# A change to a kernel

A Trainium2 kernel in raw Bass. Each change is traced through the code before it is run; then its result is given, and at the end why.

## The inputs

From the reference program:

~~~python
D_MODEL = 1024
BATCH = 1
SEQ = 256
DEPTH = 2
PLE_DIM = 256
D_FF = 2816
LN_EPS = 1e-5
DEEPNORM_ALPHA = (2 * DEPTH) ** 0.25
DEEPNORM_BETA = (8 * DEPTH) ** -0.25
MACARON_W = 0.5
RW_HEADS = 8
RW_HEAD = 64
RW_WIDTH = RW_HEADS * RW_HEAD
RW_DECAY_LORA = 64
RW_AAA_LORA = 64
RW_GATE_LORA = 160
RW_GN_EPS = 1e-5 * RW_HEAD
GLA_HEADS = 4
GLA_DK = 64
GLA_DV = 128
GLA_GATE_LORA = 16
GLA_GATE_NORM = 16.0
GLA_CHUNK = 64
GDN_HEADS = 4
GDN_DK = 128
GDN_DV = 128
GDN_CONV = 4
GDN_CHUNK = 64
HEAD_NORM_EPS = 1e-6
L2_EPS = 1e-6
N_BRANCH = 3
BRANCH_WIDTH = 512
RW_SPLITS = (RW_WIDTH, RW_WIDTH, RW_WIDTH, RW_DECAY_LORA, RW_AAA_LORA, RW_GATE_LORA)
GLA_SPLITS = (GLA_HEADS * GLA_DK, GLA_HEADS * GLA_DK, GLA_HEADS * GLA_DV, GLA_GATE_LORA, GLA_HEADS * GLA_DV)
GDN_QKV = GDN_HEADS * (2 * GDN_DK + GDN_DV)
GDN_SPLITS = (GDN_QKV, GDN_HEADS, GDN_HEADS, GDN_HEADS * GDN_DV)
RW_IN = sum(RW_SPLITS)
D_IN = sum(GROUP_SPLITS)
GRID_W = 64
CTX_LEN = 256
N_MIXERS = 2
def setup_inputs(seed=0):
    out = dict(first_inputs(seed))
    for name, value in second_inputs(seed + 1).items():
        if name != "x":
            out[name + "_2"] = value
    return out
def setup_inputs(seed=0):
    import zlib
    import numpy as np
    out = dict(_drawn_inputs(seed))
    spreads = {}
    factors = {'rw_w2': 8.0,
     'rw_a0': 8.0,
     'rw_a2': 3.638,
     'rw_k_k': 8.0,
     'rw_k_a': 8.0,
     'rw_r_k': 3.361,
     'rw_gn_g': 8.0,
     'rw_gn_b': 8.0,
     'gla_gk_w2': 8.0,
     'gla_norm_g': 8.0,
     'gdn_a_log': 3.57,
     'gdn_norm_g': 8.0,
     'ctx_2': 2.802,
     'norm_mix_w_2': 3.761,
     'attn_q_norm_2': 8.0,
     'attn_k_norm_2': 8.0,
     'hgrn_out_norm_2': 6.819,
     'norm_ffn_w_2': 3.311}
    for name, (base, spread) in spreads.items():
        noise = np.random.default_rng([zlib.crc32(name.encode()), seed]).standard_normal(out[name].shape)
        drawn = base * np.exp(spread * noise) if base else spread * noise
        out[name] = jnp.asarray(drawn.astype(out[name].dtype))
    for name, factor in factors.items():
        out[name] = (out[name] * factor).astype(out[name].dtype)
    return out
~~~

## The kernel

This version passes the check below. Parts that the changes do not touch are left out, as marked.

~~~python
from contextlib import ExitStack
import numpy as np
import concourse.bass as bass
from concourse import mybir
F32 = mybir.dt.float32
U32 = mybir.dt.uint32
ACT = mybir.ActivationFunctionType
ALU = mybir.AluOpType
AX = mybir.AxisListType
P = 128
D = 1024
KT = D // P
SEQ = 256
CTX = 256
DEPTH = 2
D_FF = 2816
FT = D_FF // P
# ... lines 18 to 21 left out
RING = 3
# ... lines 23 to 31 left out
        self.wait_ge, self.sem_inc = eng.wait_ge, eng.sem_inc
    def up(self, sem, n=1):
        self.raised[sem.name] = self.raised.get(sem.name, 0) + n
        return n
    def sent(self, sem):
        return self.raised[sem.name]
    def due(self, sem, n=1):
        self.seen[sem.name] = self.seen.get(sem.name, 0) + n
        return self.seen[sem.name]
class Banks:
    def __init__(self, banks, filled, freed):
        self.banks, self.filled, self.freed = banks, filled, freed
        self.opened = self.taken = 0
    def next_free(self):
        return self.opened + 1
    def free_bank(self):
        self.opened += 1
        return self.banks[(self.opened - 1) % len(self.banks)]
    def next_filled(self):
        return self.taken + 1
    def filled_bank(self):
        self.taken += 1
        return self.banks[(self.taken - 1) % len(self.banks)]
def constants():
    p, f = np.arange(P)[:, None], np.arange(P)[None, :]
    same = p // C == f // C
    parts = {"ident": p == f, "ones": np.ones((P, P)), "half_ones": same,
# ... lines 59 to 65 left out
    tok = np.arange(SEQ)
    pos = np.stack([tok // GRID_W, tok % GRID_W], 1).astype(np.float32)
    freq = np.float32(ROPE_THETA) ** (-(np.arange(AXIS_DIM // 2, dtype=np.float32) * np.float32(2.0) / np.float32(AXIS_DIM)))
# ... lines 69 to 75 stand in the diff
        cols.append(m.astype(np.float32))
        n += m.shape[1]
    at["causal2"] = (at["strictU"][0], 2 * P)
# ... lines 79 to 81 left out
def two_blocks(nc, a, out):
    ctx = ExitStack()
    with ctx:
        def sb(name, shape, dt=F32):
            return ctx.enter_context(nc.sbuf_tensor(name, shape, dt))
        def sem(name):
            return ctx.enter_context(nc.semaphore(name))
# ... lines 89 to 94 left out
        ada_ready = sem("ada_ready")
# ... lines 96 to 104 left out
        cols_free = sem("cols_free")
# ... lines 106 to 112 left out
        ctx_landed = sem("ctx_landed")
        ddecay_ready = sem("ddecay_ready")
        decay_ready = sem("decay_ready")
        diag_ready = sem("diag_ready")
# ... lines 117 to 123 left out
        dve_step = sem("dve_step")
# ... lines 125 to 143 left out
        lb_exp_ready = sem("lb_exp_ready")
        lb_max_ready = sem("lb_max_ready")
        lb_rows_landed = sem("lb_rows_landed")
# ... lines 147 to 202 left out
        xT_ready = sem("xT_ready")
        x_landed = sem("x_landed")
# ... lines 205 to 210 stand in the diff
        to_dve = Banks(psum[:4], dve_bank_filled, dve_bank_freed)
        to_act = Banks(psum[4:], act_bank_filled, act_bank_freed)
        ring = sb("ring", [P, RING, 8, 512])
        xtok = sb("xtok", [P, 2, D])
        ctok = sb("ctok", [P, 2, D])
        xT = sb("xT", [P, KT, 512])
        lnp = sb("lnp", [P, 2, D])
        cst = sb("cst", [P, CST_COLS])
        def const(name):
            off, n = CST_AT[name]
            return cst[:, off:off + n]
        ident, ones, half_ones, head_sel = const("ident"), const("ones"), const("half_ones"), const("head_sel")
# ... lines 223 to 225 left out
        rows = sb("rows", [P, P])
# ... lines 227 to 229 left out
        gnp = sb("gnp", [P, 2, 512])
# ... lines 231 to 237 stand in the diff
        arena_cols = (nc.sbuf_bytes_remaining - 64) // 4
        arena_cols -= arena_cols % 16
        arena = sb("arena", [P, arena_cols])
        def at(off, *shape):
            n = int(np.prod(shape))
            assert off + n <= arena_cols, (off, shape, arena_cols)
            v = arena[:, off:off + n]
            if len(shape) == 2:
                v = v.rearrange("p (a b) -> p a b", a=shape[0])
            if len(shape) == 3:
                v = v.rearrange("p (a b c) -> p a b c", a=shape[0], b=shape[1])
            if len(shape) == 4:
                v = v.rearrange("p (a b c d) -> p a b c d", a=shape[0], b=shape[1], c=shape[2])
            return v
        hid = arena[:, 0:FT * 512]
        silu_buf = at(FT * 512, 2, 512)
        block = ctx.enter_context(nc.Block())
# ... lines 255 to 273 left out
            def ffn(w_gate, g0, w_up, u0, w_down, modulation=None, marks=()):
                for b in range(FT // 2):
                    if b in marks:
                        modulation(1)
                    load((0, 0, k_rows(w_gate, g0 + 256 * b, 256)), (0, 256, k_rows(w_up, u0 + 256 * b, 256)))
                for half in range(2):
                    for k0 in range(0, FT, 8):
                        load((0, 0, k_rows(w_down, 512 * half, 512)[:, k0:min(k0 + 8, FT)]))
# ... lines 282 to 291 left out
        def first_loads(load, wide, ffn):
            ada = iter([(n // 12, n % 12 * 512) for n in range(DEPTH * 6 * D // 512)])
            def modulation(n):
                for _ in range(n):
# ... lines 296 to 303 stand in the diff
                wide(W[l], GLA0 + 1040, 512)
# ... lines 305 to 307 left out
                for n in range(3):
# ... lines 309 to 320 stand in the diff
                self.blocks = self.ada = 0
                self.to_release = 0
                self.landed = {}
            def mm(self, o, lhsT, rhs, start=True, stop=True):
                return self.e.matmul(o, lhsT, rhs, start=start, stop=stop, skip_group_check=True)
            def turn(self, o, x, n=P):
                return self.e.transpose(o, x, ident[0:n, 0:n])
            def release(self, mm):
                if self.to_release:
                    self.to_release -= 1
                    mm.then_inc(block_used, 1)
            def block(self, parts=1):
                n = self.blocks % RING
                self.landed[n] = self.landed.get(n, 0) + 16 * parts
                self.wait_ge(block_landed[n], self.landed[n])
                self.blocks += 1
                return ring[:, n]
            def used(self):
                self.to_release += 1
        def pe_program(eng):
            pe = Tensor(eng)
            pe.sem_inc(block_used, pe.up(block_used, RING))
# ... lines 343 to 359 stand in the diff
            for g in range(0, len(widths), per):
                pe.wait_ge(banks.freed, banks.next_free())
                bank = banks.free_bank()
                mine = widths[g:g + per]
                for j, w in enumerate(mine):
                    for k in range(KT):
# ... lines 366 to 369 left out
                        if j == len(mine) - 1 and k == KT - 1:
                            mm.then_inc(banks.filled, 1)
                    c0 += w
        def pe_tok(pe, blk, banks, c0, w, lhs, tts=(0, 1), K=KT, start=True, last=True, opened=None):
            if opened is None:
                opened = []
                for _ in tts:
                    pe.wait_ge(banks.freed, banks.next_free())
                    opened.append(banks.free_bank())
            for tt, bank in zip(tts, opened):
                for k in range(K):
                    mm = pe.mm(bank[:, 0:w], lhs(k, tt), blk[:, k, c0:c0 + w], start and k == 0, last and k == K - 1)
                    if k == 0:
                        pe.release(mm)
                    if last and k == K - 1:
                        mm.then_inc(banks.filled, 1)
            return opened
        def x_lhs(k, tt):
# ... lines 388 to 394 stand in the diff
                between(b)
                blk = pe.block(2)
                if T == SEQ:
                    pe_T(pe, blk, to_act, 0, [P, P], T)
                    pe_T(pe, blk, to_dve, 256, [P, P], T)
                else:
                    for j in range(2):
# ... lines 402 to 409 stand in the diff
                    blk = pe.block()
                    lhs = hid_lhs(T)
                    opened = pe_tok(pe, blk, to_dve, 0, 512, lambda k, tt: lhs(k0 + k, tt), tts, n, k0 == 0,
                                    k0 + n == FT, opened)
                    pe.used()
        def act_turn_x(act, tts):
# ... lines 416 to 424 left out
            act.sem_inc(xT_ready, act.up(xT_ready))
        def act_ffn(act, T, between=None):
            for g in range(FT * T // 512):
                if between:
                    between(g)
                act.wait_ge(to_act.filled, to_act.next_filled())
                bank = to_act.filled_bank()
                act.wait_ge(silu_used, act.due(silu_used))
                ins = act.e.activation(silu_buf[:, act.silus % 2], bank[:], ACT.Silu)
                ins.then_inc(to_act.freed, act.up(to_act.freed))
                act.wait_ge(to_act.freed, act.sent(to_act.freed))
                act.sem_inc(silu_ready, act.up(silu_ready))
                act.silus += 1
        def dve_ffn(dve, T, gate_rows=None):
# ... lines 439 to 452 left out
        def dve_residual_norm(dve, scale, gated=None):
# ... lines 454 to 487 left out
        def dve_ln_rows(dve, gain):
            v = nc.vector
            for tt in range(2):
# ... lines 491 to 496 left out
                ins = v.scalar_tensor_tensor(out=x, in0=lnp[:, 1], scalar=gain, in1=x, op0=ALU.mult, op1=ALU.add)
# ... lines 498 to 506 stand in the diff
                dve.wait_ge(x_turned, dve.due(x_turned))
# ... lines 508 to 510 left out
        def act_std(act, n=2):
            for _ in range(n):
                act.wait_ge(var_ready, act.due(var_ready))
                act.e.activation(small[:, 3:4], small[:, 2:3], ACT.Sqrt).then_inc(std_ready, act.up(std_ready))
                act.wait_ge(std_ready, act.sent(std_ready))
        def act_prepare_sqrt(act):
# ... lines 517 to 558 stand in the diff
# ... lines 559 to 1278 left out
        def act_levels(act, F, scale, forward=True, late_unit=None):
# ... lines 1280 to 1887 left out
        def dve_ple(dve):
            v = nc.vector
            def gated(half, tt, x):
                dve.wait_ge(ple_ready, dve.due(ple_ready))
                ins = v.tensor_tensor(p_gate[:, half, tt], p_gate[:, half, tt], p_proj[:, half, tt], ALU.mult)
                ins.then_inc(dve_step, dve.up(dve_step))
                dve.wait_ge(dve_step, dve.sent(dve_step))
                v.tensor_tensor(x, x, p_gate[:, half, tt], ALU.add).then_inc(dve_step, dve.up(dve_step))
                dve.wait_ge(dve_step, dve.sent(dve_step))
            return gated
        HID = FT * 512 + 1024
        xn = at(HID, 2, 2, D)
        MIX_W, FFN_W, ADA_B = 0, 16, 32
        mod = modp[:, 0:DEPTH * 96].rearrange("p (l a s) -> p l a s", l=DEPTH, s=2)
        Amod = modp[:, 208:272].rearrange("p (l w k s) -> p l w k s", l=DEPTH, w=2, k=KT)
        lbc = modp[:, 272:304]
        lb, omlb = lbc[:, 0:8], lbc[:, 8:16]
# ... lines 1905 to 1947 stand in the diff
        def act_ada_turn(act):
# ... lines 1949 to 1955 stand in the diff
# ... lines 1956 to 1986 left out
        def pe_norm_mod(pe, streams):
            for s in streams:
                pe.wait_ge(xn_ready, pe.due(xn_ready))
                for q in range(4):
                    pe.wait_ge(to_act.freed, to_act.next_free())
                    bank = to_act.free_bank()
                    for j in range(2):
                        for tt in range(2):
                            kt = 2 * q + j
                            o = j * SEQ + tt * P
                            mm = pe.turn(bank[:, o:o + P], xn[:, s, tt, kt * P:(kt + 1) * P])
                            if j and tt:
                                mm.then_inc(to_act.filled, 1)
        def act_norm_mod(act, l, which, streams):
            act_prepare_sqrt(act)
            for s in streams:
                for tt in range(2):
# ... lines 2004 to 2009 stand in the diff
                    bank = to_act.filled_bank()
                    for j in range(2):
                        kt = 2 * q + j
# ... lines 2013 to 2021 left out
            act.sem_inc(xT_ready, act.up(xT_ready))
# ... lines 2023 to 2043 left out
        def dve_norm_mod(dve, streams):
            for s in streams:
                for tt in range(2):
                    for half in range(2):
                        dve_half_stats(dve, stream_tok[s][:, tt, 512 * half:512 * half + 512], 2 * s + tt, half)
# ... lines 2049 to 2075 stand in the diff
                c_ = slice(half * 512, (half + 1) * 512)
                for s in streams:
                    for tt in range(2):
# ... lines 2079 to 2086 left out
                        dve_half_stats(dve, x, 2 * s + tt, half)
# ... lines 2088 to 2094 stand in the diff
        qk_tok = t(4, QKH * 64)
        av_tok = t(4, 256)
        kz = t(8, P)
# ... lines 2098 to 2101 left out
        asq = at(t.o, QKH * 64)
# ... lines 2103 to 2126 stand in the diff
                            o = (4 * q + k) * P
                            mm = pe.turn(bank[:, k * P:(k + 1) * P], src[:, o:o + P])
# ... lines 2129 to 2195 left out
        def attention_units():
# ... lines 2197 to 2204 stand in the diff
                        ins = e.copy(qk_tok[:, tt, half * 512:(half + 1) * 512], bank[:])
# ... lines 2206 to 2209 left out
                    e.copy(qk_tok[:, tt, 1024:1280], bank[:, 0:256]).then_inc(act_step, act.up(act_step))
                    act.wait_ge(act_step, act.sent(act_step))
# ... lines 2212 to 2228 stand in the diff
            act.sem_inc(qkT_ready, act.up(qkT_ready))
# ... lines 2230 to 2271 left out
        def dve_attention(dve):
            v = nc.vector
            v.memset(kz[:], 0.0).then_inc(dve_step, dve.up(dve_step))
# ... lines 2275 to 2281 stand in the diff
                v.tensor_tensor(sq3, x, x, ALU.mult).then_inc(dve_step, dve.up(dve_step))
# ... lines 2283 to 2300 left out
                if tt < 2:
# ... lines 2302 to 2318 left out
                    v.tensor_tensor(x1, tmp(0), tmp(1), ALU.subtract).then_inc(dve_step, dve.up(dve_step))
# ... lines 2320 to 2326 stand in the diff
                    ins = v.tensor_copy(kzv[:, :, par, 64 * par:64 * par + 64], x[:, 16:20])
# ... lines 2328 to 2332 left out
            banks = list(score_banks)
# ... lines 2334 to 2392 left out
        hQ = u(KT * SEQ)
# ... lines 2394 to 2398 left out
        hk = [[ctok[:].rearrange("p a b -> p (a b)").rearrange("p (k t) -> p k t", k=KT),
               hgate.rearrange("p a b -> p (a b)").rearrange("p (k t) -> p k t", k=KT)],
# ... lines 2401 to 2407 stand in the diff
            return x.rearrange("p k t -> p (k t)")
        def pe_hgrn(pe):
            pe.wait_ge(xT_ready, pe.due(xT_ready))
# ... lines 2411 to 2595 left out
        def dve_hgrn(dve):
# ... lines 2597 to 2713 left out
            for tt in range(2):
# ... lines 2715 to 2717 left out
                v.tensor_tensor(y, y, lnp[:, 1], ALU.mult).then_inc(dve_step, dve.up(dve_step))
# ... lines 2719 to 2723 left out
        def second_loads(load, wide, ffn):
# ... lines 2725 to 2728 left out
            for c0 in (2 * D, 4 * D, 0, 3 * D, D):
# ... lines 2730 to 2736 stand in the diff
            mm = pe.turn(bank[:, 0:P], rows[:])
            mm.then_inc(to_dve.filled, 1)
# ... lines 2739 to 2747 stand in the diff
            pe_norm_mod(pe, (0, 1))
            pe_hgrn(pe)
# ... lines 2750 to 2760 stand in the diff
            act_norm_mod(act, 1, 0, (0, 1))
# ... lines 2762 to 2766 left out
        def dve_parameters(dve):
            v = nc.vector
            dve.wait_ge(to_dve.filled, to_dve.next_filled())
# ... lines 2770 to 2776 stand in the diff
                v.tensor_tensor(mod[:, l], mod[:, l], b, ALU.add).then_inc(dve_step, dve.up(dve_step))
# ... lines 2778 to 2786 left out
            v.tensor_copy(lbc[:, 0:16], bank[:, 0:16]).then_inc(to_dve.freed, dve.up(to_dve.freed))
            dve.wait_ge(to_dve.freed, dve.sent(to_dve.freed))
            m_ = lbc[:, 16:24]
            v.tensor_tensor(m_, lbc[:, 0:8], lbc[:, 8:16], ALU.max).then_inc(dve_step, dve.up(dve_step))
            dve.wait_ge(dve_step, dve.sent(dve_step))
            v.tensor_tensor(lbc[:, 0:8], lbc[:, 0:8], m_, ALU.subtract).then_inc(dve_step, dve.up(dve_step))
            dve.wait_ge(dve_step, dve.sent(dve_step))
            ins = v.tensor_tensor(lbc[:, 8:16], lbc[:, 8:16], m_, ALU.subtract)
            ins.then_inc(lb_max_ready, dve.up(lb_max_ready))
            dve.wait_ge(lb_max_ready, dve.sent(lb_max_ready))
            dve.wait_ge(lb_exp_ready, dve.due(lb_exp_ready))
            v.tensor_tensor(m_, lbc[:, 0:8], lbc[:, 8:16], ALU.add).then_inc(dve_step, dve.up(dve_step))
# ... lines 2799 to 2801 left out
            v.tensor_tensor(lbc[:, 24:32], lbc[:, 0:8], m_, ALU.mult).then_inc(dve_step, dve.up(dve_step))
            dve.wait_ge(dve_step, dve.sent(dve_step))
            v.tensor_tensor(lbc[:, 16:24], lbc[:, 8:16], m_, ALU.mult).then_inc(dve_step, dve.up(dve_step))
# ... lines 2805 to 2808 left out
            v.tensor_tensor(lb, lbc[:, 16:24], lbc[:, 24:32], ALU.subtract).then_inc(dve_step, dve.up(dve_step))
            dve.wait_ge(dve_step, dve.sent(dve_step))
            v.tensor_scalar(omlb, lb, -1.0, 1.0, ALU.mult, ALU.add).then_inc(dve_step, dve.up(dve_step))
# ... lines 2812 to 2820 stand in the diff
# ... lines 2821 to 2825 left out
            for tt in range(2):
                dve_rstd(dve, tt)
                ins = v.scalar_tensor_tensor(out=xtok[:, tt], in0=xtok[:, tt], scalar=small[:, 4:5], in1=lnp[:, 1],
# ... lines 2829 to 2835 stand in the diff
            e.dma_start(rows[16:32, :], a["norm_ffn_w_2"].rearrange("l (r p) -> (l r) p", p=P)).then_inc(rows2_landed, 16)
# ... lines 2837 to 2847 stand in the diff
            e.dma_start(cst[:, LVL0:LVL0 + 3 * P], a["cst"][:, LVL0:LVL0 + 3 * P]).then_inc(lvl_landed, 16)
            pool.wait_ge(lnp_free, pool.due(lnp_free))
            e.dma_start(lnp[:, 1], a["hgrn_out_norm_2"][0:1, :].broadcast_to([P, D])).then_inc(out_norm_landed, 16)
            pool.wait_ge(out_norm_used, pool.due(out_norm_used))
            e.dma_start(lnp[:, 1], a["final_norm_w_2"].rearrange("(a n) -> a n", a=1).broadcast_to([P, D])
# ... lines 2853 to 2896 stand in the diff
            dve.sem_inc(x_ready, dve.up(x_ready))
# ... lines 2898 to 2909 stand in the diff
            def ln(l, n):
                for j, w in enumerate((a["ln_g"], a["ln_b"])):
                    e.dma_start(lnp[:, j], w[l, n:n + 1, :].broadcast_to([P, D])).then_inc(ln_landed, 16)
            for l in range(DEPTH):
# ... lines 2914 to 2917 left out
                for n in range(1, 4):
                    if n > 1:
# ... lines 2920 to 2925 stand in the diff
            sp_program(eng)
        @block.tensor
        def _(eng):
            pe_program(eng)
        @block.scalar
        def _(eng):
# ... lines 2932 to 2970 left out
~~~

## The check

Each version is built for the chip and then run in the instruction-level simulator with its race detector on. The run must end, and the outputs must be finite and agree with the reference within bounds. A version can fail by a data race, a semaphore race, a deadlock, NaN or inf, wrong values, a read of memory that it has not written, or a refusal by the build. The simulator fills memory that was never written with NaN and refuses most reads of bytes that still belong to an earlier tile.

## Change 1, to the kernel above

~~~diff
--- before.py
+++ after.py
@@ -69,7 +69,6 @@
     ang = (pos[:, :, None] * freq).astype(np.float32)
     table = np.stack([np.cos(ang), np.sin(ang)], 1).reshape(SEQ // P, P, 2 * AXIS_DIM)
     parts["rope"] = table.transpose(1, 0, 2).reshape(P, -1)
-    parts["pair_sel"] = p % 32 == np.arange(2)[None, :]
     at, cols, n = {}, [], 0
     for name, m in parts.items():
         at[name] = (n, m.shape[1])
@@ -205,6 +204,7 @@
         x_ready = sem("x_ready")
         x_rows_ready = sem("x_rows_ready")
         x_turned = sem("x_turned")
+        xT_dve_ready = sem("xT_dve_ready")
         xn_ready = sem("xn_ready")
         block_landed = [sem(f"block_landed{i}") for i in range(RING)]
         psum = [ctx.enter_context(nc.psum_tensor(f"bank{i}", [P, 512], F32)) for i in range(8)]
@@ -231,7 +231,7 @@
         normg = sb("normg", [P, 2, P])
         ab_par = sb("ab_par", [P, 2, 4])
         modp = sb("modp", [P, 304])
-        rope, pair_sel = const("rope"), const("pair_sel")
+        rope = const("rope")
         LVL0 = CST_AT["lvl"][0]
         ln_cols = cst[:, LVL0:LVL0 + P]
         c_wide = cst[:, LVL0 + P:LVL0 + 3 * P].rearrange("p (k m) -> p k m", k=KT)
@@ -296,8 +296,8 @@
                     l2, c0 = next(ada)
                     wide(a["ada_w_2"][l2], c0, 512)
             for l in range(DEPTH):
-                ffn(a["ffn_w1"][l, 0], 0, a["ffn_w3"][l, 0], 0, a["ffn_w2"][l, 0], modulation, IN_FFN[0])
-                modulation(IN_TRANSITION[0])
+                ffn(a["ffn_w1"][l, 0], 0, a["ffn_w3"][l, 0], 0, a["ffn_w2"][l, 0], modulation, IN_FFN)
+                modulation(IN_TRANSITION[l][0])
                 wide(W[l], 1536, 288)
                 wide(W[l], 0, 1536)
                 wide(W[l], GLA0, 1024)
@@ -309,12 +309,12 @@
                     wide(W[l], GATE0 + 1024 * n, 1024)
                     load((None, 0, k_rows(a["w_branch"][l, n], 0, 1024)))
                 wide(a["w_o"][l], 0, 1024)
-                modulation(IN_TRANSITION[1])
-                ffn(a["ffn_w1"][l, 1], 0, a["ffn_w3"][l, 1], 0, a["ffn_w2"][l, 1], modulation, IN_FFN[1])
-                modulation(IN_TRANSITION[2])
+                modulation(IN_TRANSITION[l][1])
+                ffn(a["ffn_w1"][l, 1], 0, a["ffn_w3"][l, 1], 0, a["ffn_w2"][l, 1], modulation, IN_FFN)
+                modulation(IN_TRANSITION[l][2])
                 load((None, 0, k_rows(a["ple_w_proj"][l], 0, 1024)))
                 wide(a["ple_w_gate"][l], 0, 1024)
-                modulation(IN_TRANSITION[3])
+                modulation(IN_TRANSITION[l][3])
         class Tensor(Side):
             def __init__(self, eng):
                 super().__init__(eng)
@@ -343,17 +343,17 @@
             pe.wait_ge(consts_landed, pe.due(consts_landed, 16))
             first_pe(pe)
             second_pe(pe)
-        def pe_turn_x(pe, tts):
+        def pe_turn_x(pe, tts, banks):
             for tt, src in tts:
                 pe.wait_ge(x_ready, pe.due(x_ready))
                 for q in range(2):
-                    pe.wait_ge(to_act.freed, to_act.next_free())
-                    bank = to_act.free_bank()
+                    pe.wait_ge(banks[q].freed, banks[q].next_free())
+                    bank = banks[q].free_bank()
                     for k in range(4):
                         kt = 4 * q + k
                         mm = pe.turn(bank[:, k * P:(k + 1) * P], src[:, kt * P:(kt + 1) * P])
                         if k == 3:
-                            mm.then_inc(to_act.filled, 1)
+                            mm.then_inc(banks[q].filled, 1)
         def pe_T(pe, blk, banks, c0, widths, T=SEQ, x=None):
             x = xT if x is None else x
             per = 512 // T
@@ -388,7 +388,7 @@
             return xT[:, k, tt * P:(tt + 1) * P]
         def hid_lhs(T):
             return lambda k, tt: hid[:, k * T + tt * P:k * T + (tt + 1) * P]
-        def pe_ffn(pe, T, between):
+        def pe_ffn(pe, T, between, before_down=None, between_halves=None):
             tts = tuple(range(T // P))
             pe.wait_ge(xT_ready, pe.due(xT_ready))
             for b in range(FT // 2):
@@ -402,8 +402,12 @@
                         pe_T(pe, blk, to_act, j * P, [P], T)
                         pe_T(pe, blk, to_dve, 256 + j * P, [P], T)
                 pe.used()
+            if before_down:
+                before_down()
             pe.wait_ge(hidden_ready, pe.due(hidden_ready))
             for half in range(2):
+                if half and between_halves:
+                    between_halves()
                 opened = None
                 for k0 in range(0, FT, 8):
                     n = min(8, FT - k0)
@@ -498,9 +502,12 @@
                 ins.then_inc(dve_step, dve.up(dve_step))
                 dve.wait_ge(dve_step, dve.sent(dve_step))
             dve.sem_inc(ln_used, dve.up(ln_used))
-        def dve_layer_norm(dve, scale, gated=None, last=False):
+        def dve_layer_norm(dve, l, n, scale, gated=None):
+            last = (l, n) == (DEPTH - 1, 3)
             dve.wait_ge(ln_landed, dve.due(ln_landed, 32))
             dve_residual_norm(dve, scale, gated)
+            if not last:
+                dve_ln_turn(dve, l, n, 1, 1)
             dve_ln_rows(dve, 1.0 if last else ALPHA)
         def dve_scale_x(dve):
             for tt in range(2):
@@ -517,42 +524,60 @@
             ins = act.e.activation(small[:, 60:61], ones[:, 0:1], ACT.Sqrt)
             ins.then_inc(act_step, act.up(act_step))
             act.wait_ge(act_step, act.sent(act_step))
-        def act_ln_turn(act, l, n, tt, between=None):
-            for q in range(2):
+        def act_ln_turn(act, l, n, tt, qs, between=None):
+            for q in qs:
                 act.wait_ge(to_act.filled, to_act.next_filled())
                 bank = to_act.filled_bank()
                 for k in range(4):
-                    kt = 4 * q + k
-                    g = ln_cols[:, 32 * l + 8 * n + kt:32 * l + 8 * n + kt + 1]
-                    b = ln_cols[:, 64 + 32 * l + 8 * n + kt:64 + 32 * l + 8 * n + kt + 1]
-                    ins = act.e.activation(xT[:, kt, tt * P:(tt + 1) * P], bank[:, k * P:(k + 1) * P], ACT.Identity,
+                    g, b = ln_gb(l, n, 4 * q + k)
+                    ins = act.e.activation(xT[:, 4 * q + k, tt * P:(tt + 1) * P], bank[:, k * P:(k + 1) * P], ACT.Identity,
                                            scale=g, bias=b)
                     done = to_act.freed if k == 3 else act_step
                     ins.then_inc(done, act.up(done))
                     act.wait_ge(done, act.sent(done))
-                if between and q == 0:
-                    between()
+                    if between and q == 0 and k == 2:
+                        between()
             act.sem_inc(x_turned, act.up(x_turned))
+        def ln_gb(l, n, kt):
+            o = 32 * l + 8 * n + kt
+            return ln_cols[:, o:o + 1], ln_cols[:, 64 + o:65 + o]
+        def dve_ln_turn(dve, l, n, tt, q):
+            dve.wait_ge(to_dve.filled, to_dve.next_filled())
+            bank = to_dve.filled_bank()
+            for k in range(4):
+                g, b = ln_gb(l, n, 4 * q + k)
+                ins = nc.vector.tensor_scalar(xT[:, 4 * q + k, tt * P:(tt + 1) * P], bank[:, k * P:(k + 1) * P], g, b,
+                                              ALU.mult, ALU.add)
+                done = to_dve.freed if k == 3 else dve_step
+                ins.then_inc(done, dve.up(done))
+                dve.wait_ge(done, dve.sent(done))
+            dve.sem_inc(xT_dve_ready, dve.up(xT_dve_ready))
         def act_transition(act, l, n):
             act_prepare_sqrt(act)
             act_std(act, 1)
-            act_ln_turn(act, l, n, 0, lambda: act_std(act, 1))
-            rest = IN_TRANSITION[n]
-            act_ada_product(act)
-            act_ln_turn(act, l, n, 1)
+            act_ln_turn(act, l, n, 0, (0, 1), lambda: act_std(act, 1))
+            products = IN_TRANSITION[l][n]
+            if products:
+                act_ada_product(act)
+            act_ln_turn(act, l, n, 1, (0,))
             act.sem_inc(xT_ready, act.up(xT_ready))
-            for _ in range(rest - 1):
+            for _ in range(products - 1):
+                act_ada_turn(act)
                 act_ada_product(act)
+            if products:
                 act_ada_turn(act)
-            act_ada_turn(act)
-        def pe_transition(pe, n):
-            pe_turn_x(pe, X2[:1])
-            pe_ada_product(pe)
-            pe_turn_x(pe, X2[1:])
-            for _ in range(IN_TRANSITION[n] - 1):
+        def pe_transition(pe, l, n):
+            pe_turn_x(pe, X2[:1], (to_act, to_act))
+            products = IN_TRANSITION[l][n]
+            if products:
                 pe_ada_product(pe)
+            pe_turn_x(pe, X2[1:], (to_act, to_dve))
+            for _ in range(products - 1):
                 pe_ada_turn(pe)
-            pe_ada_turn(pe)
+                pe_ada_product(pe)
+            if products:
+                pe_ada_turn(pe)
+            pe.wait_ge(xT_dve_ready, pe.due(xT_dve_ready))
         X2 = [(0, xtok[:, 0]), (1, xtok[:, 1])]
         class Bump:
             def __init__(self, start):
@@ -1905,43 +1930,42 @@
         stream_tok = (xtok, ctok)
         SH1, SC1, GT1, SH2, SC2, GT2 = range(6)
         ADA_BLOCKS = DEPTH * 6 * D // 512
-        ada_rows = at(arena_cols - 2 * 512, 2, 512)
-        ln_rows = at(arena_cols - 3 * 512, P)
-        IN_TRANSITION = (2, 2, 2, 1)
-        IN_FFN = ((2, 5, 8), (2, 5))
-        assert sum(IN_TRANSITION) + sum(len(m) for m in IN_FFN) == ADA_BLOCKS // DEPTH
+        ada_rows = at(arena_cols - 2 * P, 2, P)
+        ln_rows = at(arena_cols - 3 * P, P)
+        lb_rows = at(arena_cols - 3 * P, P)
+        IN_TRANSITION = ((2, 2, 2, 2), (2, 2, 0, 0))
+        IN_FFN = (2, 5, 8)
+        assert sum(sum(n) for n in IN_TRANSITION) + 2 * DEPTH * len(IN_FFN) == ADA_BLOCKS
         def pe_ada_product(pe):
             blk = pe.block()
             pe.wait_ge(to_act.freed, to_act.next_free())
             bank = to_act.free_bank()
             for k in range(KT):
-                quarter = slice(32 * (k % 4), 32 * (k % 4) + 32)
-                mm = pe.mm(bank[quarter, :], c_wide[:, k], blk[:, k, :], k < 4, k >= 4)
-                if k == 0:
-                    pe.release(mm)
-                if k == KT - 1:
-                    mm.then_inc(to_act.filled, 1)
+                for j in range(4):
+                    mm = pe.mm(bank[32 * j:32 * j + 32, 0:P], c_wide[:, k], blk[:, k, j * P:(j + 1) * P],
+                               k == 0, k == KT - 1)
+                    if k == j == 0:
+                        pe.release(mm)
+                    if k == KT - 1 and j == 3:
+                        mm.then_inc(to_act.filled, 1)
             pe.used()
         def pe_ada_turn(pe):
             pe.wait_ge(ada_rows_ready, pe.due(ada_rows_ready))
             pe.wait_ge(to_act.freed, to_act.next_free())
             bank = to_act.free_bank()
-            for j in range(4):
-                mm = pe.mm(bank[:, 2 * j:2 * j + 2], ada_rows[:, pe.ada % 2, j * P:(j + 1) * P], pair_sel)
-                if j == 3:
-                    mm.then_inc(to_act.filled, 1)
+            pe.turn(bank[:, 0:P], ada_rows[:, pe.ada % 2]).then_inc(to_act.filled, 1)
             pe.ada += 1
-        def ffn_ada(marks, product, turn):
+        def ffn_ada(product, turn):
             def between(b):
-                if b - 1 in marks:
+                if b - 1 in IN_FFN:
                     turn()
-                if b in marks:
+                if b in IN_FFN:
                     product()
             return between
         def act_ada_product(act):
             act.wait_ge(to_act.filled, to_act.next_filled())
             bank = to_act.filled_bank()
-            act.e.copy(ada_rows[:, act.ada_rows % 2], bank[:]).then_inc(to_act.freed, act.up(to_act.freed))
+            act.e.copy(ada_rows[:, act.ada_rows % 2], bank[:, 0:P]).then_inc(to_act.freed, act.up(to_act.freed))
             act.wait_ge(to_act.freed, act.sent(to_act.freed))
             act.sem_inc(ada_rows_ready, act.up(ada_rows_ready))
             act.ada_rows += 1
@@ -1949,7 +1973,9 @@
             act.wait_ge(to_act.filled, to_act.next_filled())
             bank = to_act.filled_bank()
             n = act.ada
-            act.e.copy(modp[:, 8 * n:8 * n + 8], bank[:, 0:8]).then_inc(to_act.freed, act.up(to_act.freed))
+            ins = act.e.copy(modp[:, 8 * n:8 * n + 8].rearrange("p (j s) -> p j s", s=2),
+                             bank[:, 0:P].rearrange("p (j m) -> p j m", j=4)[:, :, 0:2])
+            ins.then_inc(to_act.freed, act.up(to_act.freed))
             act.wait_ge(to_act.freed, act.sent(to_act.freed))
             act.ada += 1
         def pe_turn_c(pe):
@@ -2004,6 +2030,8 @@
                     act.wait_ge(var_ready, act.due(var_ready))
                     act.e.activation(small[:, 3:4], small[:, 2:3], ACT.Sqrt).then_inc(std_ready, act.up(std_ready))
                     act.wait_ge(std_ready, act.sent(std_ready))
+            act_norm_evict(act, l, which, streams)
+        def act_norm_evict(act, l, which, streams):
             for s in streams:
                 for q in range(4):
                     act.wait_ge(to_act.filled, to_act.next_filled())
@@ -2049,27 +2077,26 @@
                     dve_norm_tile(dve, s, tt)
         def dve_gate_rows(dve, l, which, streams, diag):
             v = nc.vector
-            for s in streams:
-                for q in range(2):
-                    for k in range(4):
-                        kt = 4 * q + k
-                        v.tensor_scalar(diag[:, k * P:(k + 1) * P], ident, mod[:, l, which * KT + kt, s:s + 1], None,
-                                               ALU.mult).then_inc(dve_step, dve.up(dve_step))
-                        dve.wait_ge(dve_step, dve.sent(dve_step))
-                    dve.sem_inc(diag_ready, dve.up(diag_ready))
-                    dve.wait_ge(to_dve.filled, to_dve.next_filled())
-                    bank = to_dve.filled_bank()
-                    ins = v.tensor_copy(lnp[:, s, q * 512:(q + 1) * 512], bank[:])
-                    ins.then_inc(to_dve.freed, dve.up(to_dve.freed))
-                    dve.wait_ge(to_dve.freed, dve.sent(to_dve.freed))
+            groups = [(s, q) for s in streams for q in range(2)]
+            for i, (s, q) in enumerate(groups):
+                k0 = which * KT + 4 * q
+                ins = v.tensor_tensor(diag[:, i].rearrange("p (k n) -> p k n", k=4), ident.unsqueeze(1).broadcast_to([P, 4, P]),
+                                      mod[:, l, k0:k0 + 4, s:s + 1].broadcast_to([P, 4, P]), ALU.mult)
+                ins.then_inc(diag_ready, dve.up(diag_ready))
+                dve.wait_ge(diag_ready, dve.sent(diag_ready))
+            for s, q in groups:
+                dve.wait_ge(to_dve.filled, to_dve.next_filled())
+                bank = to_dve.filled_bank()
+                ins = v.tensor_copy(lnp[:, s, q * 512:(q + 1) * 512], bank[:])
+                ins.then_inc(to_dve.freed, dve.up(to_dve.freed))
+                dve.wait_ge(to_dve.freed, dve.sent(to_dve.freed))
         def pe_gate_rows(pe, streams, diag):
-            for s in streams:
-                for q in range(2):
-                    pe.wait_ge(diag_ready, pe.due(diag_ready))
-                    pe.wait_ge(to_dve.freed, to_dve.next_free())
-                    bank = to_dve.free_bank()
-                    mm = pe.mm(bank[:], ones, diag)
-                    mm.then_inc(to_dve.filled, 1)
+            for i in range(2 * len(streams)):
+                pe.wait_ge(diag_ready, pe.due(diag_ready))
+                pe.wait_ge(to_dve.freed, to_dve.next_free())
+                bank = to_dve.free_bank()
+                mm = pe.mm(bank[:], ones, diag[:, i])
+                mm.then_inc(to_dve.filled, 1)
         def dve_gated_residual(dve, streams, tmp, norm=True):
             v = nc.vector
             for half in range(2):
@@ -2088,7 +2115,7 @@
                         if norm and half:
                             dve_norm_tile(dve, s, tt)
         gtmp_row = at(HID + 4 * D, 512)
-        diag = at(HID + 4 * D + 512, 512)
+        diag = at(HID + 4 * D + 512, 4, 512)
         t = Bump(0)
         QKH = 20
         oT = t(8, 512)
@@ -2103,24 +2130,28 @@
         rope_t = Pb[:].rearrange("p a b c -> p (a b c)")
         qkn = at(t.o + QKH * 64, 2, 64)
         am = at(t.o + QKH * 64 + P, 64)
-        adiag = at(t.o + QKH * 64 + P + 64, 512)
+        adiag = at(t.o + QKH * 64 + P + 64, 4, 512)
+        QKV_ORDER = (2, 3, 0, 1)
         def pe_attention(pe):
             pe.wait_ge(xT_ready, pe.due(xT_ready))
             blks = []
-            for tt in range(5):
-                for b in range(3 if tt < 4 else 0):
-                    if tt == 0:
+            for n in range(5):
+                for b in range(3 if n < 4 else 0):
+                    if n == 0:
                         blks.append(pe.block())
-                    pe_tok(pe, blks[b], to_act, 0, 512, x_lhs, (tt,))
-                if tt == 3:
+                    pe_tok(pe, blks[b], to_act, 0, 512, x_lhs, (QKV_ORDER[n],))
+                if n == 3:
                     for _ in range(3):
                         pe.used()
-                if tt == 0:
+                if n == 0:
+                    pe_norm_mod(pe, (0,))
+                    continue
+                if n == 1:
                     pe_gate_rows(pe, (0, 1), adiag)
-                    continue
+                    pe.wait_ge(xT_ready, pe.due(xT_ready))
                 pe.wait_ge(qk_tile_ready, pe.due(qk_tile_ready))
-                for src, n in ((qk_tok[:, tt - 1], 2), (kz[:].rearrange("p a b -> p (a b)"), 2)):
-                    for q in range(n):
+                for src in (qk_tok[:, QKV_ORDER[n - 1]], kz[:].rearrange("p a b -> p (a b)")):
+                    for q in range(2):
                         pe.wait_ge(to_act.freed, to_act.next_free())
                         bank = to_act.free_bank()
                         for k in range(4):
@@ -2197,8 +2228,9 @@
             return [(h, s) for s in range(2) for h in range(16)]
         def act_attention(act):
             e = act.e
-            for tt in range(5):
-                if tt < 4:
+            for n in range(5):
+                if n < 4:
+                    tt = QKV_ORDER[n]
                     for half in range(2):
                         act.wait_ge(to_act.filled, to_act.next_filled())
                         bank = to_act.filled_bank()
@@ -2212,17 +2244,20 @@
                     e.copy(av_tok[:, tt], bank[:, 256:512]).then_inc(to_act.freed, act.up(to_act.freed))
                     act.wait_ge(to_act.freed, act.sent(to_act.freed))
                     act.sem_inc(qkv_ready, act.up(qkv_ready))
-                if tt:
+                if n == 0:
+                    act_norm_evict(act, 0, 0, (0,))
+                else:
+                    t0 = QKV_ORDER[n - 1] * P
                     for dst in (qT, kTz):
                         for q in range(2):
                             act.wait_ge(to_act.filled, to_act.next_filled())
                             bank = to_act.filled_bank()
-                            ins = e.copy(dst[:, 4 * q:4 * q + 4, (tt - 1) * P:tt * P],
+                            ins = e.copy(dst[:, 4 * q:4 * q + 4, t0:t0 + P],
                                          bank[:].rearrange("p (k t) -> p k t", k=4))
                             ins.then_inc(to_act.freed, act.up(to_act.freed))
                             act.wait_ge(to_act.freed, act.sent(to_act.freed))
                     act.sem_inc(qk_tile_turned, act.up(qk_tile_turned))
-                if tt < 4:
+                if n < 4:
                     act.wait_ge(qk_var_ready, act.due(qk_var_ready))
                     e.activation(am[:, 0:20], am[:, 0:20], ACT.Sqrt).then_inc(qk_std_ready, act.up(qk_std_ready))
                     act.wait_ge(qk_std_ready, act.sent(qk_std_ready))
@@ -2275,7 +2310,7 @@
             dve.wait_ge(dve_step, dve.sent(dve_step))
             dve_gate_rows(dve, 0, GT1, (0, 1), adiag)
             dve.wait_ge(qk_norm_landed, dve.due(qk_norm_landed, 32))
-            for tt in range(4):
+            for tt in QKV_ORDER:
                 dve.wait_ge(qkv_ready, dve.due(qkv_ready))
                 x = qk_tok[:, tt].rearrange("p (h n) -> p h n", n=64)
                 sq3 = asq.rearrange("p (h n) -> p h n", n=64)
@@ -2320,7 +2355,7 @@
                     dve.wait_ge(dve_step, dve.sent(dve_step))
                     v.tensor_tensor(x2, tmp(2), tmp(3), ALU.add).then_inc(dve_step, dve.up(dve_step))
                     dve.wait_ge(dve_step, dve.sent(dve_step))
-                if tt:
+                if tt != QKV_ORDER[0]:
                     dve.wait_ge(qk_tile_turned, dve.due(qk_tile_turned))
                 kzv = kz[:].rearrange("p (g r) n -> p g r n", r=2)
                 for par in range(2):
@@ -2401,7 +2436,7 @@
               [xT_halves[:, 0], xT_halves[:, 1]]]
         ho = ctok
         h_tmp = hF[:, 0:D]
-        hdiag = hQ[:, 0:512]
+        hdiag = hQ[:, 0:1024].rearrange("p (a n) -> p a n", a=2)
         hrow_tmp = hQ[:, 512:1024]
         lvl_batches = [[(h, tt) for h in range(4 * b, 4 * b + 4)] for tt in range(2) for b in range(2)]
         def flat(x):
@@ -2730,7 +2765,7 @@
                 wide(w_, c0, D)
             wide(a["hgrn_w_o_2"][0], 0, D)
             ffn(a["ffn_w_in_2"][1], 0, a["ffn_w_in_2"][1], D_FF, a["ffn_w_out_2"][1])
-        def second_pe(pe):
+        def pe_parameters(pe):
             pe.wait_ge(rows2_landed, pe.due(rows2_landed, 16 * 4))
             pe.wait_ge(to_dve.freed, to_dve.next_free())
             bank = to_dve.free_bank()
@@ -2739,9 +2774,14 @@
             pe.wait_ge(lb_rows_landed, pe.due(lb_rows_landed, 16))
             pe.wait_ge(to_dve.freed, to_dve.next_free())
             bank = to_dve.free_bank()
-            mm = pe.turn(bank[:, 0:16], rows[0:16, :], 16)
+            mm = pe.turn(bank[:, 0:16], lb_rows[0:16, :], 16)
             mm.then_inc(to_dve.filled, 1)
-            pe_norm_mod(pe, (0, 1))
+        def act_parameters(act):
+            act.sem_inc(ada_ready, act.up(ada_ready))
+            act.wait_ge(lb_max_ready, act.due(lb_max_ready))
+            act.e.activation(lbc[:, 0:16], lbc[:, 0:16], ACT.Exp).then_inc(lb_exp_ready, act.up(lb_exp_ready))
+            act.wait_ge(lb_exp_ready, act.sent(lb_exp_ready))
+        def second_pe(pe):
             pe_attention(pe)
             pe_norm_mod(pe, (0, 1))
             pe_ffn(pe, 512, gate_rows_at(lambda: pe_gate_rows(pe, (0, 1), diag)))
@@ -2750,11 +2790,7 @@
             pe_norm_mod(pe, (0,))
             pe_ffn(pe, SEQ, gate_rows_at(lambda: pe_gate_rows(pe, (0,), diag)))
         def second_act(act):
-            act.sem_inc(ada_ready, act.up(ada_ready))
-            act.wait_ge(lb_max_ready, act.due(lb_max_ready))
-            act.e.activation(lbc[:, 0:16], lbc[:, 0:16], ACT.Exp).then_inc(lb_exp_ready, act.up(lb_exp_ready))
-            act.wait_ge(lb_exp_ready, act.sent(lb_exp_ready))
-            act_norm_mod(act, 0, 0, (0, 1))
+            act_std(act)
             act_attention(act)
             act_norm_mod(act, 0, 1, (0, 1))
             act_ffn(act, 512)
@@ -2770,7 +2806,6 @@
             bank = to_dve.filled_bank()
             v.tensor_copy(cols[:], bank[:, 0:P]).then_inc(to_dve.freed, dve.up(to_dve.freed))
             dve.wait_ge(to_dve.freed, dve.sent(to_dve.freed))
-            dve.sem_inc(cols_free, dve.up(cols_free))
             dve.wait_ge(ada_ready, dve.due(ada_ready))
             for l in range(DEPTH):
                 b = cols[:, ADA_B + 48 * l:ADA_B + 48 * (l + 1)].unsqueeze(2).broadcast_to([P, 48, 2])
@@ -2812,9 +2847,7 @@
             dve.wait_ge(dve_step, dve.sent(dve_step))
         def second_dve(dve):
             v = nc.vector
-            dve_parameters(dve)
-            dve.wait_ge(ctx_landed, dve.due(ctx_landed, 16))
-            dve_norm_mod(dve, (0, 1))
+            dve_norm_mod(dve, (0,))
             dve_attention(dve)
             dve_ffn(dve, 512, lambda: dve_gate_rows(dve, 0, GT2, (0, 1), diag))
             dve_gated_residual(dve, (0, 1), gtmp_row)
@@ -2829,7 +2862,7 @@
                                                     op0=ALU.mult, op1=ALU.mult)
                 ins.then_inc(result_ready, dve.up(result_ready))
                 dve.wait_ge(result_ready, dve.sent(result_ready))
-        def second_pool(pool):
+        def pool_second_inputs(pool):
             e = pool.e
             pool.wait_ge(cols_free, pool.due(cols_free))
             e.dma_start(rows[0:16, :], a["norm_mix_w_2"].rearrange("l (r p) -> (l r) p", p=P)).then_inc(rows2_landed, 16)
@@ -2837,11 +2870,12 @@
             for l in range(DEPTH):
                 e.dma_start(rows[32 + 48 * l:80 + 48 * l, :], a["ada_b_2"][l].rearrange("(r p) -> r p", p=P)
                             ).then_inc(rows2_landed, 16)
+            e.dma_start(lb_rows[0:16, :], a["hgrn_lb_logits_2"].rearrange("l (r p) -> (l r) p", p=P)
+                        ).then_inc(lb_rows_landed, 16)
+            e.dma_start(ctok[:], a["ctx_2"][0].rearrange("(t p) d -> p t d", p=P)).then_inc(ctx_landed, 16)
+        def second_pool(pool):
+            e = pool.e
             pool.wait_ge(ln_used, pool.due(ln_used))
-            e.dma_start(ctok[:], a["ctx_2"][0].rearrange("(t p) d -> p t d", p=P)).then_inc(ctx_landed, 16)
-            pool.wait_ge(cols_free, pool.due(cols_free))
-            e.dma_start(rows[0:16, :], a["hgrn_lb_logits_2"].rearrange("l (r p) -> (l r) p", p=P)
-                        ).then_inc(lb_rows_landed, 16)
             for j, n in enumerate(("attn_q_norm_2", "attn_k_norm_2")):
                 e.dma_start(qkn[:, j], a[n][0:1, :].broadcast_to([P, 64])).then_inc(qk_norm_landed, 16)
             pool.wait_ge(ln_cols_used, pool.due(ln_cols_used))
@@ -2853,44 +2887,44 @@
                         ).then_inc(final_norm_landed, 16)
         def first_pe(pe):
             pe_turn_c(pe)
-            pe_turn_x(pe, X2)
+            pe_turn_x(pe, X2, (to_act, to_act))
             pe.wait_ge(c_cols_ready, pe.due(c_cols_ready))
-            ada = [ffn_ada(marks, lambda: pe_ada_product(pe), lambda: pe_ada_turn(pe)) for marks in IN_FFN]
+            ada = ffn_ada(lambda: pe_ada_product(pe), lambda: pe_ada_turn(pe))
             for l in range(DEPTH):
-                pe_ffn(pe, SEQ, ada[0])
-                pe_transition(pe, 0)
+                last = l == DEPTH - 1
+                pe_ffn(pe, SEQ, ada)
+                pe_transition(pe, l, 0)
                 pe_mix(pe, l)
-                pe_transition(pe, 1)
-                pe_ffn(pe, SEQ, ada[1])
-                pe_transition(pe, 2)
+                pe_transition(pe, l, 1)
+                if last:
+                    pe_ffn(pe, SEQ, ada, lambda: pe_parameters(pe), lambda: pe_norm_mod(pe, (1,)))
+                else:
+                    pe_ffn(pe, SEQ, ada)
+                pe_transition(pe, l, 2)
                 pe_ple(pe)
-                if l < DEPTH - 1:
-                    pe_transition(pe, 3)
-                else:
-                    for _ in range(IN_TRANSITION[3]):
-                        pe_ada_product(pe)
-                        pe_ada_turn(pe)
+                if not last:
+                    pe_transition(pe, l, 3)
         def first_act(act):
             act_turn_c(act)
             act_turn_x(act, X2)
-            ada = [ffn_ada(marks, lambda: act_ada_product(act), lambda: act_ada_turn(act)) for marks in IN_FFN]
+            ada = ffn_ada(lambda: act_ada_product(act), lambda: act_ada_turn(act))
             for l in range(DEPTH):
-                act_ffn(act, SEQ, ada[0])
+                last = l == DEPTH - 1
+                act_ffn(act, SEQ, ada)
                 act_transition(act, l, 0)
                 act_mix(act, l)
                 act_transition(act, l, 1)
-                act_ffn(act, SEQ, ada[1])
+                act_ffn(act, SEQ, ada)
+                if last:
+                    act_parameters(act)
+                    act_norm_mod(act, 0, 0, (1,))
                 act_transition(act, l, 2)
                 act_ple(act)
-                if l < DEPTH - 1:
+                if not last:
                     act_transition(act, l, 3)
-                else:
-                    act_prepare_sqrt(act)
-                    for _ in range(IN_TRANSITION[3]):
-                        act_ada_product(act)
-                        act_ada_turn(act)
-                    act_std(act)
             act.sem_inc(ln_cols_used, act.up(ln_cols_used))
+            act_prepare_sqrt(act)
+            act_std(act)
         def first_dve(dve):
             dve.wait_ge(x_landed, dve.due(x_landed, 16))
             dve.sem_inc(x_ready, dve.up(x_ready))
@@ -2898,12 +2932,16 @@
             dve_scale_x(dve)
             for l in range(DEPTH):
                 dve_ffn(dve, SEQ)
-                dve_layer_norm(dve, 0.5)
+                dve_layer_norm(dve, l, 0, 0.5)
                 dve_mix(dve, l)
-                dve_layer_norm(dve, 1.0)
+                dve_layer_norm(dve, l, 1, 1.0)
                 dve_ffn(dve, SEQ)
-                dve_layer_norm(dve, 0.5)
-                dve_layer_norm(dve, 1.0, dve_ple(dve), last=(l == DEPTH - 1))
+                if l == DEPTH - 1:
+                    dve_parameters(dve)
+                    dve.wait_ge(ctx_landed, dve.due(ctx_landed, 16))
+                    dve_norm_mod(dve, (1,))
+                dve_layer_norm(dve, l, 2, 0.5)
+                dve_layer_norm(dve, l, 3, 1.0, dve_ple(dve))
         def first_pool(pool):
             e = pool.e
             e.dma_start(cst[:], a["cst"]).then_inc(consts_landed, 16)
@@ -2920,6 +2958,8 @@
                         pool.wait_ge(ln_used, pool.due(ln_used))
                     ln(l, n)
                     if n == 2:
+                        if l == DEPTH - 1:
+                            pool_second_inputs(pool)
                         pool_ple(pool, l)
         @block.sync
         def _(eng):
~~~

### Trace

1. The hunks in order.
 - The constant `pair_sel` goes, in both places.
 - A semaphore `xT_dve_ready` is added.
 - `IN_TRANSITION` is indexed by layer, and `IN_FFN` is one tuple.
 - `pe_turn_x` takes two bank sets, and `pe_ffn` gets two hooks.
 - DVE evicts one quarter of xT (tt 1, q 1).
 - The ada product and turn are rewritten, with `ada_rows`, `ln_rows` and `lb_rows` at the arena tail.
 - `act_norm_evict` is split off.
 - Gate rows use a diag of 4 (or 2) blocks.
 - Attention takes tiles in order 2, 3, 0, 1, with stream 0's norm inside it.
 - Parameters, the ctx load and stream 1's norm move into layer 1's second FFN.

2. Ada blocks: does the count close? 2*6*1024/512 = 24. The transitions give 8 + 4 = 12, and the FFNs 2*2*3 = 12. The loads call `modulation(1)` before FFN block b in (2, 5, 8), and PE's `between(b)` takes its block at the same b. Turns come at 3, 6 and 9, inside 11 trips on PE and on ACT (22*256/512 = 11). Layer 1 has zero products in transitions 2 and 3, on the load side too. All 24 are turned before `act_parameters` raises `ada_ready`.

3. The ada product writes `bank[32 * j:32 * j + 32, 0:P]` with start at k == 0. The Trainium skill's PSUM page says that a starting matmul clears the bank's bits for the quadrants it writes, so the four j groups, one per quadrant, do not clear each other. c_wide is 256/8 = 32 columns, so 32 output rows fit. After the transpose, column 32j+s holds stream s of slice j. The `[:, :, 0:2]` copy puts it at 8n+2j+s, the place the former pair_sel matmul used.

4. Transition order on PE: turn tt0 (two to_act banks), product, turn tt1 (one to_act, one to_dve), then turn/product, then turn. ACT: two quarters, product, one quarter, turn/product, turn. These match. DVE takes its to_dve bank after `dve_residual_norm`, behind any down banks. PE ends on `xT_dve_ready`. `xtok[:, 1]` is overwritten only after ACT's x_turned and DVE's own filled wait, so both quarters' reads are done. In the last LN neither side does this turn.

5. DVE now reads ln_cols, while `ln_cols_used` comes from ACT alone. Can the pool's cst load overtake DVE? `second_pool` first waits on `ln_used`, which DVE raises after the turn in the same LN call. The last such turn is at (1, 2), and the pool's final wait covers at least that. Closed.

6. The moved parameters. PE fills two to_dve banks after the up blocks and before the hidden wait; DVE takes them after `dve_ffn`. ACT reaches `act_parameters` after its 11 trips. PE then fills down half 0 and needs xn_ready; DVE's `dve_norm_mod(dve, (1,))` needs only ACT's stds from `act_norm_mod`, not the down banks. No cycle. The pool issues the rows, lb_rows and ctx loads at n == 2, after ln_used of n = 1. The remaining `cols_free` wait is the former first one, whose raise could not have been the removed line, since that line ran behind rows2_landed.

7. xT_ready order. `act_norm_mod(act, 0, 0, (1,))` raises it (X) before transition (1, 2) raises it (Y). A wait in layer 1's PLE, if there is one, is met by X. Can the PLE gate matmul then read xT before ACT's quarters? pe_ple and act_ple are left out. The loads put ple_w_proj first. `dve_ple` takes no banks, so ACT must evict projection and gate. With the 1024-wide projection over two token tiles, four to_act banks are opened; the fourth waits for the eviction of the transition's last to_act bank, which follows all of ACT's xT writes. DVE's quarter is covered by `xT_dve_ready`. If the gate is interleaved by half, this chain is thinner, and the unseen lines decide. Attention's first wait is met by Y and its second by stream 0's evict, so the totals agree.

8. Stream 1's norm writes xT columns 256 to 511 by the stream layout, while this FFN at T = 256 reads 0 to 255. xn[1] lies at 12288+2048 = 14336 to 16384, above hid and silu_buf. What pool_ple writes there, and whether ctok has an earlier user, stands in left-out lines.

9. Attention, n = 0: PE fills three tile-2 banks, then four norm banks. ACT evicts all seven, then waits for qk_var_ready. DVE is held in `dve_gate_rows` until PE's gate rows, which follow three tile-3 banks. Four banks are free by then, so PE gets through and DVE goes on. No deadlock. `pe.wait_ge(xT_ready, ...)` precedes tile 0.

10. Does attention scratch overwrite xn[0] (12288 to 14336) before PE turns it? oT, qk_tok, av_tok and kz end at 4096+5120+1024+1024 = 11264. qT and kTz are written by ACT at n >= 1, after it evicted every norm bank. rope_t is for tt < 2, which now comes later. asq and adiag start at t.o, beyond these tensors.

11. Gate rows: a [P,4,P] product of two fp32 SBUF operands with zero-step broadcasts is legal on DVE. Each diag block is raised separately, and PE's reads finish before DVE's copies. hrow_tmp overlaps hdiag[1], but `dve_gate_rows` has waited for both fills before the residual. Diag ends at 12288+4096+512+2048 = 18944; adiag grows by 6 KiB, and arena_cols cannot be formed from what is printed. Whether hQ columns 512 to 1023 are idle during gate rows in hgrn is left out.

12. Std counts: after the loop ACT runs act_std for the final LN, then `second_act` runs it for stream 0. DVE asks for two and two. lb_rows shares ln_rows' place, whose reader finished long before, and ada_rows does not overlap it.

13. No printed line gives a failure. The riskiest access is the PLE gate's read of xT under the shifted xT_ready count, closed by the `banks.freed` wait before the fourth projection bank. The forecast is a pass, with a data race around PLE or moved scratch as the main remaining risk.

Verdict before the run: it passes the check (chance of passing: 70 in 100).

### Result

The version passed the check. It also gave the right result on a Trainium2 chip.

## Why change 1 passed

A near version deadlocked:

~~~text
DeadlockException: Deadlock detected!
simulate(): machine quiescent with 7 timeline(s) still parked — deadlock:
  Core 0: PE waits for SP, SP waits for PE.
  Core 0: PE is stuck at I-7502 (EventSemaphore, just before kernel.py:325): block_landed2 (Sem223) is 1024 and must be >= 1040. SP I-391 (DMACopy, kernel.py:272) would add 16, but SP is stuck at it; 24 more instructions would add to it.
  Core 0: SP is stuck at I-391 (DMACopy, kernel.py:272): block_used (Sem110) is 146 and must be >= 147. PE I-7503 (Matmult, kernel.py:325) would add 1, but comes 1 instruction after I-7502, where PE is stuck; 50 more instructions would add to it.
[cut]
~~~

From that version to this one:

~~~diff
--- before.py
+++ after.py
@@ -2135,7 +2135,9 @@
         def pe_attention(pe):
             pe.wait_ge(xT_ready, pe.due(xT_ready))
-            blks = [pe.block() for _ in range(3)]
+            blks = []
             for n in range(5):
                 for b in range(3 if n < 4 else 0):
+                    if n == 0:
+                        blks.append(pe.block())
                     pe_tok(pe, blks[b], to_act, 0, 512, x_lhs, (QKV_ORDER[n],))
                 if n == 3:
~~~

The easiest break lies in how `pe_attention` takes its three weight blocks from a ring of `RING = 3` slots. `used()` only adds to `to_release`; the `block_used` increment is sent by `release(mm)`, which `pe_tok` calls on the k == 0 matmul of its next call. The last block used before attention is therefore still unreleased when attention starts.

The passing version has `if n == 0:` and `blks.append(pe.block())` directly before each `pe_tok`. The b = 0 matmul pays the owed release before the third block is awaited, so SP can reload that slot.

The near version calls `pe.block()` three times first. Its message fits: PE waits for `block_landed2` at 1024 of 1040, SP's DMACopy I-391 would add 16 but waits for `block_used` at 146 of 147, and Matmult I-7503, one instruction after PE's wait I-7502, would add that 1. That the unpaid release belongs to the previous user of slot 2 is likely, since the lines before attention are partly left out.

The rule comes from the code and the message: with three slots, three blocks cannot be awaited while one release hangs on a later matmul. The chip run also gave the right result; no chip run of the near version is shown.

The trace in hindsight. No step's conclusion is false here; step 10 only misplaces `adiag`, which starts at `t.o + QKH * 64 + P + 64`, not at `t.o`.

No single step decided the outcome. Step 9 checked deadlock in attention through PSUM banks, semaphores and `qk_var_ready`, and its counts hold, but it did not follow `block_used` and the ring, where the near version hangs. The pass was reached without testing that risk.

Step 7 rested on the left-out `pe_ple` and `act_ple`, step 8 on left-out uses of xn and ctok, step 10 on the unprinted placement of qT and kTz, step 5 on the unprinted count of `ln_used` waits, and step 11 on an unformed arena total and left-out hQ use. The pass shows that none of these failed the check in the simulator.

To carry over. Where a ring slot's release rides on a later matmul, check before taking several blocks in a row that the owed release is issued before the wait that needs the last slot.
